# A change to a kernel

A Trainium2 kernel in raw Bass. Each change is traced through the code before it is run; then its result is given, and at the end why.

## The inputs

From the reference program:

~~~python
D_MODEL = 1024
BATCH = 1
SEQ = 256
DEPTH = 1
ATTN_HEADS = 6
ATTN_HEAD_DIM = 64
ATTN_WIDTH = ATTN_HEADS * ATTN_HEAD_DIM
MOBA_BLOCK = 256
MOBA_TOPK = 3
MOBA_QUERY_CHUNK = 64
SSD_HEADS = 6
SSD_HEAD_DIM = 64
SSD_WIDTH = SSD_HEADS * SSD_HEAD_DIM
SSD_GROUPS = 2
SSD_STATE = 128
SSD_CONV = 4
SSD_CHUNK = 128
XBC_WIDTH = SSD_WIDTH + 2 * SSD_GROUPS * SSD_STATE
POOL_WINDOWS = (2, 4, 8, 16)
POOL_GROUPS = len(POOL_WINDOWS)
POOL_GROUP_DIM = 64
POOL_WIDTH = POOL_GROUPS * POOL_GROUP_DIM
MIX_WIDTH = ATTN_WIDTH + SSD_WIDTH + POOL_WIDTH
IN_PROJ_WIDTH = 3 * ATTN_WIDTH + SSD_WIDTH + XBC_WIDTH + SSD_HEADS + POOL_WIDTH
FFN_HIDDEN = ((8 * D_MODEL // 3 + 255) // 256) * 256
NORM_EPS = 1e-6
NEG_INF = -1e30
CTX_LEN = 256
GRID_W = 64
N_HEADS = 8
HEAD_DIM = 64
D_ATTN = N_HEADS * 2 * HEAD_DIM
D_HYENA = D_MODEL
SHORT_CONV = 3
FILTER_EMB = 33
FILTER_ORDER = 64
DECAY_TARGET = 1e-2
FAST_DECAY_PCT = 0.3
SLOW_DECAY_PCT = 1.5
D_FF = 2816
ROPE_THETA = 10000.0
def setup_inputs(seed=0):
    out = dict(first_inputs(seed))
    for name, value in second_inputs(seed + 1).items():
        if name != "x":
            out[name + "_2"] = value
    return out
def setup_inputs(seed=0):
    import zlib
    import numpy as np
    out = dict(_drawn_inputs(seed))
    spreads = {}
    factors = {'conv_b': 3.688,
     'b_ada_2': 3.528,
     'norm_g_2': 4.758,
     'hy_conv_b_2': 8.0,
     'filt_b1_2': 6.502,
     'filt_b2_2': 5.885,
     'filt_b3_2': 4.794,
     'filt_freq_2': 8.0,
     'lambda_k1_2': 8.0,
     'subln_g_2': 8.0}
    for name, (base, spread) in spreads.items():
        noise = np.random.default_rng([zlib.crc32(name.encode()), seed]).standard_normal(out[name].shape)
        drawn = base * np.exp(spread * noise) if base else spread * noise
        out[name] = jnp.asarray(drawn.astype(out[name].dtype))
    for name, factor in factors.items():
        out[name] = (out[name] * factor).astype(out[name].dtype)
    return out
~~~

## The kernel

This version passes the check below. Parts that the changes do not touch are left out, as marked.

~~~python
from contextlib import ExitStack
import numpy as np
import concourse.bass as bass
from concourse import mybir
F32 = mybir.dt.float32
F32R = mybir.dt.float32r
ALU = mybir.AluOpType
ACT = mybir.ActivationFunctionType
AX = mybir.AxisListType
P = 128
D = 1024
KD = D // P
T = 256
FH = 2816
KH = FH // P
RAW = 5
HL = 3
BANKS = 4
# ... lines 19 to 21 left out
NT1 = 3
# ... lines 23 to 62 left out
    axis, half, i = p // 32 % 2, p // 16 % 2, p % 16
# ... lines 64 to 90 left out
    return dict(consts=c, rcount=rcount, rope=rope, dft=dft, filt_z=zt, decay=np.ascontiguousarray(decay))
# ... lines 92 to 97 left out
TURNS = {
    "sq": dict(mix1=8, ffn1=4, pre2c=8, pre2x=8, post2=16, rows2=8, rows3=4),
    "acc": dict(ffn1=2, pre2c=7, pre2x=4, post2=8, rows2=4, rows3=2),
# ... lines 101 to 110 stand in the diff
SQX, SQG, PARTX, ROOTX, INVX, TMPX = 106, 110, 114, 118, 122, 126
# ... lines 112 to 119 left out
SUM, ROOT, PART, INV = 96, 108, 114, 120
SHIFT3 = 126
NORMED3 = 18
# ... lines 123 to 128 stand in the diff
KORD = (0, 1, 4, 5, 2, 6, 3, 7)
LACED = [(n, k) for k in range(3) for n in range(2)] + [(2, 0), (2, 1), (2, 2)] \
    + [(n, k) for k in (3, 4) for n in range(3)] + [(n, k) for n in range(3) for k in (5, 6, 7)]
def since(kind, m):
    turns = list(TURNS[kind])
    return sum(TURNS[kind][t] for t in turns[:turns.index(m)])
class Slab:
    def __init__(self, name, j, src, at, kt, cols, k0, first, last, bank, oc):
        self.name, self.j, self.src, self.at, self.kt, self.cols = name, j, src, at, kt, cols
        self.k0, self.first, self.last, self.bank, self.oc = k0, first, last, bank, oc
def stage_slabs(name, n=KD, cols=T, src=None, at=0, down=False, banks=(0, 1, 2, 3)):
    src = src or ("in2" if name in IN2 else name)
    at = IN2.get(name, at)
    if down:
        return [Slab(name, 3 * oc + part, src, 3 * oc + part, PARTS[part], cols, 8 * part, part == 0,
                     part == 2, banks[oc % len(banks)], oc) for oc in range(KD) for part in range(3)]
    if name == "v2":
        return [Slab(name, j, src, at + j, KD, cols, 0, True, True, None, j) for j in range(n)]
    return [Slab(name, j, src, at + j, KD, cols, 0, True, True, banks[j % len(banks)], j)
            for j in range(n)]
# ... lines 149 to 155 left out
def plan():
    st = {"in1": stage_slabs("in1", N_IN1 - 1, banks=(0, 1))}
    for x in st["in1"]:
        x.j += 1
        x.bank = IN_BANKS[x.j]
# ... lines 161 to 170 left out
    st["v2"] = stage_slabs("v2", cols=2 * T)
    for name in WOVEN[:-1]:
        st[name] = stage_slabs(name, banks=(0, 1))
# ... lines 174 to 180 stand in the diff
    work = []
    for name in ("in1", "out1", "up1", "down1", "up2", "down2"):
# ... lines 183 to 193 left out
    for j in range(3, 43):
        more = 1 if n < N_BOTH else 2
        rides["up2", j] = list(range(n, n + more))
        n += more
# ... lines 198 to 203 stand in the diff
            ring += [("ada", n) for n in rides[x.name, x.j]]
        if x.name == "v2" or x.name in ROWS:
            x.uses = list(uses)
            if x.j % 4 == 3 if x.name == "v2" else x.last:
                uses = [n + 1 for n in uses]
# ... lines 209 to 216 left out
def build(nc, d, out):
    st, work, ring = plan()
    with ExitStack() as ctx:
        def keep(name, shape, dt=F32):
            return ctx.enter_context(nc.sbuf_tensor(name, shape, dt))
        def place(at, name, shape, dt=F32):
            with ExitStack() as held:
                if at:
                    held.enter_context(nc.sbuf_tensor(f"below_{name}", [P, at // 4], F32))
                return held.enter_context(nc.sbuf_tensor(name, shape, dt))
        names = {}
        def sem(name):
            if name not in names:
                names[name] = ctx.enter_context(nc.semaphore(name))
            return names[name]
        KB = 1024
        xin = place(0, "xin", [P, KD, T])
        xr = keep("xr", [P, 2, D])
# ... lines 235 to 241 left out
        small = keep("small", [P, 256])
# ... lines 243 to 246 left out
        rinv = keep("rinv", [P, T])
# ... lines 248 to 253 left out
        nl = keep("nl", [P, KD, 2 * T], F32R)
        proj = place(0, "proj", [P, KD, 2 * T])
        ygx = place(0, "ygx", [P, 2, D])
        nh = keep("nh", [P, KD, 2 * T], F32R)
        x_, c_ = slice(0, T), slice(T, 2 * T)
# ... lines 259 to 277 left out
        sq = place(84 * KB, "sq", [P, KD, T])
# ... lines 279 to 323 left out
        xn3 = place(44 * KB, "xn3", [P, KD, T])
        parts3 = place(52 * KB, "parts3", [P, 2, KD, T], F32R)
        xtok = xr
# ... lines 327 to 332 stand in the diff
            r = 4 * n + 2 * half
# ... lines 334 to 345 left out
        ps = ctx.enter_context(nc.psum_tensor("ps", [P, 8, 512], F32))
# ... lines 347 to 351 left out
        ones, ident, tri = cc("ones", P), cc("ident", P), cc("tri", P)
        STAT = 4
# ... lines 354 to 360 stand in the diff
        def hidden(x, q, half):
            return H[:, :, q, half, :] if x.name == "up2" else H[:, 0, q, half, :]
        def streams(ap):
            return ap.rearrange("p (s n) -> p s n", s=2)
        def gate_tile(x, q):
# ... lines 366 to 371 stand in the diff
            q = {"pre2": 0, "mod2": 3, "pre3": 6}[m[:4]]
# ... lines 373 to 405 left out
        def _(pool):
# ... lines 407 to 409 left out
            def step(ins):
                nonlocal n
                n += 1
                ins.then_inc(sem("pool_step"), 1)
                pool.wait_ge(sem("pool_step"), n)
            def gather(m, tiles, to, per=1):
                for k in range(1, TURNS["acc"][m] + 1):
                    pool.wait_ge(sem("sq"), since("sq", m) + per * (k + 1))
# ... lines 418 to 423 left out
            pool.wait_ge(sem("nh"), since("nh", "mix1") + KD)
            pool.wait_ge(sem("nl"), since("nl", "mix1") + KD)
            pool.wait_ge(sem("sq"), since("sq", "mix1") + KD)
# ... lines 427 to 453 left out
                    .then_inc(sem("xg_pool"), 1)
# ... lines 455 to 457 left out
            pool.wait_ge(sem("nl"), since("nl", "ffn1") + TURNS["nl"]["ffn1"])
# ... lines 459 to 471 left out
            pool.wait_ge(sem("xg"), since("xg", "pre2c") + KD)
# ... lines 473 to 513 left out
            pool.wait_ge(bank_free[3], st["down2"][-1].uses[3] + 1)
            for m, k in enumerate((kre, kim)):
                for half in range(2):
                    w = slice(half * 512, half * 512 + 512)
# ... lines 518 to 525 stand in the diff
                    .then_inc(sem("u_ready"), 1)
            for g in range(4):
# ... lines 528 to 535 left out
                if ft:
                    pool.wait_ge(sem("re_summed"), g + 1)
                    pool.wait_ge(sem("yf_ready"), g + 1)
# ... lines 539 to 555 stand in the diff
            act.dma_start(first[:, :], d["params"][:, 0:FIRST]).then_inc(sem("par_landed"), 16)
            def split(s):
                if s >= len(work):
                    return
                x = work[s]
                r, h, n = x.g % RAW, s % HL, x.kt * P
                act.wait_ge(raw_landed[r], 16 * (x.g // RAW) + 16)
                if s >= HL:
                    act.wait_ge(slab_used, s - HL + 1)
                act.activation(hi[:, h, 0:n], raw[:, r, 0:n], ACT.Copy).then_inc(hi_done, 1)
# ... lines 566 to 569 left out
            def up(x):
                q, base = x.j // 2, PAIRS[x.name]
                if normed3(x):
# ... lines 573 to 579 left out
                        act.activation(sg[:, q % 2, 0:T], sg[:, q % 2, 0:T], ACT.Silu).then_inc(sem("gate_open"), 1)
# ... lines 581 to 587 stand in the diff
                       .then_inc(sem("gate_open"), 1)
                elif x.j % 2 == 0:
# ... lines 590 to 594 left out
                    act.activation(sg[:, q % 2, 0:x.cols], got(x), ACT.Silu)\
                       .then_inc(bank_free[x.bank], 1)
# ... lines 597 to 603 stand in the diff
                prime(1, ACT.Silu)
                for x in st[name]:
# ... lines 606 to 612 stand in the diff
                act.wait_ge(sem("xg"), since("xg", m) + k + 1)
                act.activation(nh[:, k, cols], src[:, k, :], ACT.Identity, bias=shift_of(m, k)).then_inc(sem("nh"), 1)
            def row_square(m, n, col, src, to=None):
                if n >= (2 if to is None else 1):
                    act.wait_ge(sem("sq"), since("sq", m) + n - (1 if to is None else 0))
                act.activation(squares[:, n % 2, :] if to is None else to, src, ACT.Square,
                               accum_out=small[:, col:col + 1]).then_inc(sem("sq"), 1)
            def row_root(m, n, parts, squared, col, part, to):
                act.wait_ge(sem("acc"), since("acc", m) + parts)
                act.wait_ge(sem("sq"), since("sq", m) + squared)
                act.activation(small[:, to:to + 1], small[:, col:col + 1], ACT.Sqrt,
                               scale=1.0 / D, bias=small[:, part:part + 1]).then_inc(sem("root"), 1)
            def bank_done(x, b, done):
                if b < 3:
                    act.wait_ge(sem("rows_done"), done + b + 1)
                else:
                    act.wait_ge(slab_used, x.s + 1)
            def pieces_rounded(m, between):
                if m == "pre3":
# ... lines 632 to 638 stand in the diff
                       .then_inc(sem("nh"), 1)
                    if between and n == 1:
                        between()
            def square(m, k, src, scale=1.0):
                act.activation(sq[:, k, :], src, ACT.Square, scale=scale).then_inc(sem("sq"), 1)
# ... lines 644 to 654 left out
                   .then_inc(sem("nh"), 1)
# ... lines 656 to 670 left out
                    act.wait_ge(sem("nmax_ready"), 2 * t + qt + 1)
# ... lines 672 to 687 left out
            for x in st["in1"]:
# ... lines 689 to 709 left out
                if 1 <= p <= 7:
                    j = p - 1
                    act.wait_ge(sem("u1_done"), p + 1)
                    act.activation(cT[:, j, :], u1[:, XBC1 + j, :], ACT.Identity,
                                   scale=pc("conv_w", 21 + j), bias=pc("conv_b", j))\
# ... lines 715 to 721 stand in the diff
                    act.wait_ge(sem("dt_made"), 5)
                    act.activation(CE[:, 0:2, :], ps[:, 3, 256:512].rearrange("p (a n) -> p a n", a=2),
                                   ACT.Exp).then_inc(sem("ce_exp"), 1)
                    act.activation(CE[:, 2:6, :], ps[:, 6, :].rearrange("p (a n) -> p a n", a=4),
                                   ACT.Exp).then_inc(sem("ce_exp"), 1)
# ... lines 727 to 810 left out
                    act.activation(sqc[:, k, :], ctxT[:, k, :], ACT.Square).then_inc(sem("sq"), 1)
# ... lines 812 to 835 left out
                    act.wait_ge(sem("xg_pool"), 2 + b + 1)
                else:
                    act.wait_ge(sem("xg"), since("xg", "pre2x") + b - 1)
# ... lines 839 to 854 left out
                act.wait_ge(sem("piece_made"), since("piece_made", "pre2x") + k // 2 + 1)
                act.activation(nh[:, k, x_], ps[:, 4 + k // 2, k % 2 * T:k % 2 * T + T], ACT.Identity,
                               bias=shift_of("pre2x", k)).then_inc(sem("nh"), 1)
# ... lines 858 to 860 left out
                act.wait_ge(sem("rinv"), since("rinv", "pre2x") + 3 + b // 2)
# ... lines 862 to 877 left out
                act.wait_ge(sem("rinv"), since("rinv", "post2") + NORMS2.index((1, tt)) + 1)
# ... lines 879 to 881 left out
            def operand_pair(m, n, pairs, bank, cols):
                k0, gap = pairs[n]
                act.wait_ge(sem("piece_made"), since("piece_made", m) + n + 1)
# ... lines 885 to 887 left out
                                   bias=shift_of(m, k)).then_inc(sem("xg"), 1)
                act.wait_ge(sem("xg"), since("xg", m) + 2 * n + 2)
                act.activation(nh[:, k0:k0 + gap + 1:gap, cols], xv[:, k0:k0 + gap + 1:gap, :], ACT.Copy)\
                   .then_inc(sem("nh"), 1)
# ... lines 892 to 981 left out
            for x in st["v2"]:
                if x.j % 4 != 3:
                    split(x.s + HL)
                else:
                    o = 512 * (x.j // 4)
                    for tt in range(2):
                        act.wait_ge(sem("v_done"), 3 * (x.j // 4) + tt + 1)
# ... lines 989 to 995 stand in the diff
                    act.activation(p2[:, r % 2, m, :], ps[:, 4 + m, :], ACT.Exp,
# ... lines 997 to 1012 left out
            for name in WOVEN:
                for x in st[name]:
# ... lines 1015 to 1019 left out
                    if name == "hy_v":
# ... lines 1021 to 1027 stand in the diff
                    elif name != "hy_out":
# ... lines 1029 to 1061 left out
                act.wait_ge(sem("tT_ready"), j + 1)
# ... lines 1063 to 1071 left out
            def residual_square(tt, half):
                b = 2 * tt + half
                act.wait_ge(sem("x"), since("x", "rows2") + b + 1)
                row_square("rows2", 4 + b, SUM + 4 + b, row_piece(tt, half))
            for tt in range(2):
# ... lines 1077 to 1091 stand in the diff
                split(x.s + HL)
            for b in range(4):
                bank_done(st["down3"][-1], b, 15)
# ... lines 1095 to 1102 left out
        def _(dve):
            n = 0
            def step(ins):
                nonlocal n
                n += 1
                ins.then_inc(sem("dve_step"), 1)
                return n
            def after(k):
                dve.wait_ge(sem("dve_step"), k)
# ... lines 1112 to 1124 left out
            def split(s):
                if s >= len(work):
                    return
                x = work[s]
                for m, g in x.chunks:
                    modulation(m, g)
                r, h, w = x.g % RAW, s % HL, x.kt * P
                dve.wait_ge(hi_done, s + 1)
                dve.tensor_tensor(lo[:, h, 0:w], raw[:, r, 0:w], hi[:, h, 0:w].bitcast(F32),
                                  ALU.subtract).then_inc(lo_done, 1)
            def got(x):
                return ps[:, x.bank, 0:x.cols]
# ... lines 1137 to 1143 stand in the diff
                    dve.wait_ge(sem("rinv"), since("rinv", m) + TURNS["rinv"][m])
                if normed3(x):
# ... lines 1146 to 1149 left out
                    else:
                        k = step(o)
                        dve.wait_ge(sem("gate_open"), KH + q + 1)
# ... lines 1153 to 1167 left out
                if x.name == "up3" and x.j % 2:
# ... lines 1169 to 1173 left out
                    dve.wait_ge(sem("gate_open"), KH + q + 1)
                    dve.scalar_tensor_tensor(sg[:, q % 2, x_], t, b, sg[:, q % 2, x_], ALU.add, ALU.mult)\
                       .then_inc(bank_free[x.bank], 1)
                elif x.j % 2:
# ... lines 1178 to 1181 left out
                        dve.wait_ge(bank_free[g.bank], g.use + 1)
# ... lines 1183 to 1189 stand in the diff
                    dve.tensor_tensor(hidden(x, q, 1), gate_tile(x, q), hidden(x, q, 0).bitcast(F32),
                                      ALU.subtract).then_inc(sem("hl_done"), 1)
            def reciprocal(m, to, src):
                dve.wait_ge(sem("root"), since("root", m) + 1)
                dve.reciprocal(to, src).then_inc(sem("rinv"), 1)
            def remainder(m, src, k, cols):
                dve.wait_ge(sem("nh"), since("nh", m) + k + 1)
                dve.scalar_tensor_tensor(nl[:, k, cols], src[:, k, :], shift_of(m, k), nh[:, k, cols].bitcast(F32),
                                         ALU.add, ALU.subtract).then_inc(sem("nl"), 1)
            def part(m, col, squared, to):
                dve.wait_ge(sem("sq"), since("sq", m) + squared)
                dve.tensor_scalar(small[:, to:to + 1], small[:, col:col + 1], 1.0 / D, EPS,
                                  ALU.mult, ALU.add).then_inc(sem("acc"), 1)
            def row_inverse(m, n, col, to):
                dve.wait_ge(sem("root"), since("root", m) + n + 1)
                dve.reciprocal(small[:, to:to + 1], small[:, col:col + 1]).then_inc(sem("rinv"), 1)
            def piece(t, b):
                return t[:, b // 2, b % 2 * 512:b % 2 * 512 + 512]
            def bank_done(x, b, done):
                if b < 3:
                    dve.wait_ge(sem("rows_done"), done + b + 1)
                else:
                    dve.wait_ge(slab_used, x.s + 1)
# ... lines 1213 to 1219 left out
            def times_row(x, b, to, row):
                dve.wait_ge(bank_free[b], x.uses[b] + 1)
                dve.tensor_tensor(piece(to, b), piece(xr, b), row[:, b % 2 * 512:b % 2 * 512 + 512], ALU.mult)\
                   .then_inc(sem("xg"), 1)
            def diagonal(m, n, tt, col):
                dve.wait_ge(sem("rinv"), since("rinv", m) + n)
                dve.tensor_scalar(diag[:, tt, :], ident, small[:, col:col + 1], None, ALU.mult)\
                   .then_inc(sem("diag_ready"), 1)
            def piece_remainders(m):
                first = since("nh", m)
                if m == "pre3":
                    first += 1
# ... lines 1232 to 1238 stand in the diff
                                      ps[:, bank, 0:kn * P].rearrange("p (k n) -> p k n", k=kn),
                                      nh[:, k0:k0 + kn, tk].bitcast(F32), ALU.subtract).then_inc(sem("nl"), 1)
# ... lines 1241 to 1255 left out
                dve.wait_ge(sem("nh"), since("nh", "mix1") + k + 1)
                dve.scalar_tensor_tensor(nl[:, k, x_], xin[:, k, :], pc("norm_mix", k),
                                         nh[:, k, x_].bitcast(F32), ALU.mult, ALU.subtract)\
                   .then_inc(sem("nl"), 1)
# ... lines 1260 to 1268 left out
                dve.wait_ge(sem("sq"), since("sq", "mix1") + 2 * m + 2)
# ... lines 1270 to 1283 left out
            def conv_taps(j):
                src = u1[:, XBC1 + j, :]
# ... lines 1286 to 1303 left out
                       .then_inc(sem("nmax_ready"), 1)
# ... lines 1305 to 1328 left out
            for x in st["in1"]:
# ... lines 1330 to 1347 left out
                    dve.wait_ge(sem("rinv"), since("rinv", "mix1") + 1)
# ... lines 1349 to 1362 left out
                if p == 2:
# ... lines 1364 to 1367 left out
                    after(k)
                    dve.wait_ge(sem("a_ready"), 1)
# ... lines 1370 to 1376 stand in the diff
                if p == 8:
# ... lines 1378 to 1503 left out
                    dve.wait_ge(sem("rinv"), since("rinv", "pre2c") + 1)
                if 10 <= x.j < 18:
                    k = x.j - 10
                    dve.scalar_tensor_tensor(xgc[:, k, :], ctxT[:, k, :], gain_of("pre2c", k), ric[:, :],
                                             ALU.mult, ALU.mult).then_inc(sem("xg"), 1)
# ... lines 1509 to 1519 left out
                dve.wait_ge(sem("sq"), since("sq", "pre2x") + 4 * tt + 3)
# ... lines 1521 to 1526 left out
                dve.wait_ge(sem("rinv"), since("rinv", "pre2x") + b // 2 + 1)
                if b < 2:
                    dve.wait_ge(sem("xg_pool"), 2 + b + 1)
                else:
                    dve.wait_ge(sem("xg"), since("xg", "pre2x") + b - 1)
                dve.scalar_tensor_tensor(piece(xs1, b), piece(xgf, b), small[:, INVX + b // 2:INVX + b // 2 + 1],
                                         row_pre2[:, b % 2 * 512:b % 2 * 512 + 512], ALU.mult, ALU.mult)\
                   .then_inc(sem("xg"), 1)
# ... lines 1535 to 1548 left out
                dve.wait_ge(sem("nh"), since("nh", "pre2x") + (k | 1) + 1)
                dve.scalar_tensor_tensor(nl[:, k, x_], ps[:, 4 + k // 2, k % 2 * T:k % 2 * T + T],
                                         shift_of("pre2x", k), nh[:, k, x_].bitcast(F32), ALU.add, ALU.subtract)\
                   .then_inc(sem("nl"), 1)
# ... lines 1553 to 1585 left out
                dve.wait_ge(sem("sq"), since("sq", "post2") + n + 1)
# ... lines 1587 to 1592 left out
                dve.wait_ge(sem("rinv"), since("rinv", "post2") + n + 1)
# ... lines 1594 to 1604 left out
                dve.wait_ge(sem("nh"), since("nh", m) + n + 1)
                dve.tensor_tensor(nl[:, k0:k0 + gap + 1:gap, cols], xv[:, k0:k0 + gap + 1:gap, :],
                                  nh[:, k0:k0 + gap + 1:gap, cols].bitcast(F32), ALU.subtract).then_inc(sem("nl"), 1)
# ... lines 1608 to 1669 left out
            def rotated(x):
# ... lines 1671 to 1674 left out
                part, same = rot[:, x.j % 2, 0, :], rot[:, x.j % 2, 1, :]
# ... lines 1676 to 1731 left out
            def largest(r):
                dve.wait_ge(sem("scores_ready"), NT1 + r + 1)
# ... lines 1734 to 1740 stand in the diff
                w = slice(half * 512, half * 512 + 512)
                kr, ki = kre[:, ft, w].rearrange(pair, a=2), kim[:, ft, w].rearrange(pair, a=2)
                ur, ui = (ps[:, 2 + n, :].rearrange(pair, a=2) for n in range(2))
                t0, t1 = yt[:, 0:2, :], yt[:, 2:4, :]
                dve.wait_ge(sem("uf_ready"), g + 1)
# ... lines 1746 to 1752 stand in the diff
# ... lines 1753 to 1841 left out
                   .then_inc(sem("tT_ready"), 1)
# ... lines 1843 to 1846 left out
            def gained(m, b, row, squared):
                dve.wait_ge(sem("sq"), since("sq", m) + squared)
                dve.tensor_tensor(piece(yg, b), ps[:, b, :], gain_rows[:, row, b % 2 * 512:b % 2 * 512 + 512],
                                  ALU.mult).then_inc(bank_free[b], 1)
            def added_row(m, b, n, use):
                dve.wait_ge(sem("rinv"), since("rinv", m) + n % 4 + 1)
# ... lines 1853 to 1919 stand in the diff
                    dve.scalar_tensor_tensor(parts3[:, 1, k, :], xn3[:, k, :], shift_of("pre3", k),
                                             parts3[:, 0, k, :].bitcast(F32), ALU.add, ALU.subtract)\
                       .then_inc(sem("nl"), 1)
# ... lines 1923 to 1938 left out
        def _(pe):
# ... lines 1940 to 1958 left out
                            pe.wait_ge(sem("nl"), since("nl", ready) + n // 2 + 1)
# ... lines 1960 to 1968 left out
            def dense_token_major(x):
                h, c = x.s % HL, x.j % 4
                pe.wait_ge(lo_done, x.s + 1)
                for tt in range(4):
                    if c == 0:
                        pe.wait_ge(bank_free[tt], x.uses[tt])
                    tk = slice(tt * P, tt * P + P)
# ... lines 1976 to 2009 left out
                        m.then_inc(sem("rows_done"), 1)
# ... lines 2011 to 2024 left out
                        m.then_inc(sem("rows_done"), 1)
            def hidden_rows(stream):
                def operand(k, tt):
                    tk = slice(tt % 2 * P, tt % 2 * P + P)
# ... lines 2029 to 2031 left out
            def normed(cols):
                def operand(k, tt):
                    tk = slice(cols.start + tt * P, cols.start + tt * P + P)
                    return nh[:, k, tk], nl[:, k, tk]
                return operand
            def hidden_ready(name):
# ... lines 2038 to 2045 stand in the diff
                        pe.wait_ge(sem("xg"), gains + k0 // 4 + 1)
                    else:
                        pe.wait_ge(sem("xg_pool"), pooled + k0 // 4 + 1)
                    for j in range(kn):
                        k = (k0 + j) * P
                        o = pe.transpose(ps[:, bank, j * P:j * P + P], xgr[:, tt, k:k + P], ident)
                    o.then_inc(sem("piece_made"), 1)
            def inverse_rows(diags):
                pe.wait_ge(sem("diag_ready"), diags + 2)
                for tt in range(2):
                    o = mm(ps[:, 7, tt * P:tt * P + P], ones, diag[:, tt, :], start=True, stop=True)
                o.then_inc(sem("stat"), 1)
            def fed(st_up, m):
                for x in st_up:
                    begin(x)
                    if normed3(x):
                        if x.j == NORMED3:
                            pe.wait_ge(sem("nl"), since("nl", "norm3") + KD)
# ... lines 2064 to 2070 left out
                        yield x
# ... lines 2072 to 2078 stand in the diff
            def gathered(m, acc, o):
# ... lines 2080 to 2121 left out
            def unread_products(n, bank, left, right):
                for _ in range(n):
                    mm(ps[:, bank, 0:right.shape[-1]], left, right, start=True, stop=True)
# ... lines 2125 to 2146 left out
                        pe.wait_ge(sem("nl"), since("nl", "mix1") + k + 1)
# ... lines 2148 to 2156 left out
            for x in st["in1"]:
# ... lines 2158 to 2202 left out
                if p == 11:
# ... lines 2204 to 2206 left out
                    for tt in range(2):
                        for j in range(NT1):
                            o = pe.transpose(ps[:, TURNED_IN[tt], j * P:j * P + P], cT[:, j, tt * P:tt * P + P],
                                             ident)
                    o.then_inc(sem("ssd_made"), 1)
# ... lines 2212 to 2218 stand in the diff
                if p == 12:
# ... lines 2220 to 2304 left out
                    gathered("pre2c", ric[:, :], ps[:, 5, 0:T]).then_inc(sem("stat"), 1)
# ... lines 2306 to 2331 left out
                        pe.wait_ge(sem("xg"), since("xg", "pre2x") + 2 + 2 * tt + k // 4 + 1)
# ... lines 2333 to 2335 left out
                        o.then_inc(sem("piece_made"), 1)
            pe.wait_ge(sem("nl"), since("nl", "pre2c") + KD)
# ... lines 2338 to 2350 left out
                    pe.wait_ge(sem("nl"), since("nl", "pre2x") + k + 1)
# ... lines 2352 to 2389 left out
            def turn_pair(m, n, pairs, src, bank, free):
                k0, gap = pairs[n]
                if free:
                    pe.wait_ge(sem("xg"), since("xg", m) + free)
# ... lines 2394 to 2399 left out
                o.then_inc(sem("piece_made"), 1)
# ... lines 2401 to 2480 left out
            def spectrum(g):
# ... lines 2482 to 2485 left out
                for kind in range(2):
                    for tt in range(2):
                        o = mm(ps[:, 2 + kind, :], dft[:, 4 * kind + 2 * tt + ft, :], ut_half(tt, half),
# ... lines 2489 to 2495 stand in the diff
                    pe.wait_ge(sem("yhy_ready"), j - 1)
# ... lines 2497 to 2537 left out
            for x in st["o2"][:-2]:
# ... lines 2539 to 2548 stand in the diff
def slabs_of(w):
# ... lines 2550 to 2558 left out
def kernel(**inputs):
# ... lines 2560 to 2601 left out
    arrays = dict(
# ... lines 2603 to 2608 left out
        up2=pair_slabs(g["w_ff_in_2"][0, 0]), down2=(g["w_ff_out_2"][0, 0].reshape(KH // 2, 2, P, 2, 512)
                                                     .transpose(3, 0, 2, 1, 4).reshape(KH, P, D)),
        up3=pair_slabs(g["w_ff_in_2"][0, 1]), down3=g["w_ff_out_2"][0, 1].reshape(KH, P, D),
        in2=w_in2, hy_out=slabs_of(g["w_hy_out_2"][0]), da_out=slabs_of(g["w_da_out_2"][0]),
        o2=g["w_o_2"][0].reshape(KD, P, D), filt_w4=np.ascontiguousarray(
# ... lines 2614 to 2621 left out
~~~

## The check

Each version is built for the chip and then run in the instruction-level simulator with its race detector on. The run must end, and the outputs must be finite and agree with the reference within bounds. A version can fail by a data race, a semaphore race, a deadlock, NaN or inf, wrong values, a read of memory that it has not written, or a refusal by the build. The simulator fills memory that was never written with NaN and refuses most reads of bytes that still belong to an earlier tile.

## Change 1, to the kernel above

~~~diff
--- before.py
+++ after.py
@@ -101,10 +101,10 @@
     "stat": dict(mix1=1, ffn1=1, pre2c=1, pre3=1),
     "root": dict(mix1=1, ffn1=2, pre2c=1, pre2x=4, post2=8, rows2=4, rows3=2),
     "rinv": dict(mix1=1, ffn1=3, pre2c=1, pre2x=4, post2=8, rows2=5, rows3=2),
-    "xg": dict(ffn1=2, pre2c=8, pre2x=6, mod2x=8, mod2c=8, rows2=2, norm3=5),
-    "nh": dict(mix1=8, ffn1=6, pre2c=8, pre2x=8, mod2x=4, mod2c=4, pre3=7, norm3=8),
-    "nl": dict(mix1=8, ffn1=6, pre2c=8, pre2x=8, mod2x=4, mod2c=4, pre3=7, norm3=8),
-    "piece_made": dict(ffn1=6, pre2x=4, mod2x=4, mod2c=4, pre3=6),
+    "xg": dict(ffn1=2, pre2c=8, pre2x=6, mod2x=8, mod2c=8, rows2=4, norm3=4),
+    "nh": dict(mix1=8, ffn1=6, pre2c=8, pre2x=8, mod2x=4, mod2c=4, pre3=5, norm3=8),
+    "nl": dict(mix1=8, ffn1=6, pre2c=8, pre2x=8, mod2x=4, mod2c=4, pre3=5, norm3=8),
+    "piece_made": dict(ffn1=6, pre2x=4, mod2x=4, mod2c=4, pre3=4),
     "x": dict(final1=4, post2=8, rows2=4, rows3=5),
 }
 SQ1, PART1, ROOT1, INV1 = 96, 100, 102, 104
@@ -123,6 +123,10 @@
 OUT_PARTS = ((0, 0, 512), (0, 512, 512), (1, 0, 512), (1, 512, 256), (1, 768, 256))
 PIECES = ((4, 0, 4, 0), (6, 0, 2, 1), (7, 2, 2, 1), (5, 4, 4, 0), (3, 4, 2, 1), (2, 6, 2, 1))
 PIECES_OF_PAIR = (2, 3, 5, 6)
+PIECES3 = ((4, 0, 4, 0), (5, 4, 4, 0), (6, 0, 4, 1), (7, 4, 4, 1))
+PIECES3_OF_PAIR = (3, 3, 4, 4)
+BANKS3 = (4, 5, 6, 0, 1, 2)
+SPLIT3 = 3
 SPECTRA_BANKS, BY_SCALAR = (5, 6, 1, 3, 5, 6, 1, 3), (4, 5)
 SPECTRUM_AT = (10, 12, 14, 16)
 GATE_AT = (0, 1, 4, 5, 2, 3, 6, 7)
@@ -174,7 +178,7 @@
     for name in ("hy_out", "da_out"):
         st[name] = stage_slabs(name)
     st["o2"] = row_slabs_of("o2", KD)
-    st["up3"] = stage_slabs("up3", 2 * KH, cols=T + 2)
+    st["up3"] = stage_slabs("up3", 2 * KH, cols=T + 2, banks=BANKS3)
     for x in st["up3"][NORMED3:]:
         x.cols = 2 * T
     st["down3"] = row_slabs_of("down3", KH)
@@ -198,6 +202,8 @@
     uses, ring, w = [0] * 8, [], 0
     for s, x in enumerate(work):
         x.s, x.g = s, len(ring)
+        if x is st["up3"][0]:
+            uses[4:7] = [0] * 3
         ring.append(("weights", x))
         x.chunks = []
         if (x.name, x.j) in rides:
@@ -327,6 +333,8 @@
         gain_rows = place(70 * KB, "gain_rows", [P, 3, D])
         yg = place(92 * KB, "yg", [P, 2, D])
         xgr = place(0, "xgr", [P, 2, D])
+        yp = place(8 * KB, "yp", [P, 2, D])
+        gg = place(16 * KB, "gg", [P, D])
         squares = place(100 * KB, "squares", [P, 2, 512])
         diag = place(105 * KB, "diag", [P, 2, P])
         def halves(x, n, half):
@@ -354,7 +362,7 @@
         raw_landed = [sem(f"raw_landed{r}") for r in range(RAW)]
         hi_done, lo_done, slab_used = sem("hi_done"), sem("lo_done"), sem("slab_used")
         ada_used = sem("ada_used")
-        bank_free = [sem(f"bank_free{b}") for b in range(BANKS)]
+        bank_free = [sem(f"bank_free{b}") for b in range(max(BANKS, *BANKS3) + 1)]
         block = ctx.enter_context(nc.Block())
         PAIRS = {"up1": 0, "up2": KH, "up3": 2 * KH}
         STREAMS = ("x", "c")
@@ -366,6 +374,10 @@
             return streams(sg[:, q % 2, :]) if x.name == "up2" else sg[:, q % 2, 0:T]
         def normed3(x):
             return x.name == "up3" and x.j >= NORMED3
+        def split_behind(x):
+            return x.name != "up3" or x.j >= SPLIT3
+        def pieces_of(m):
+            return PIECES3 if m == "pre3" else PIECES
         def left_of(x):
             return sg[:, x.j // 2 % 2, x.j % 2 * T:x.j % 2 * T + T]
         def shift_of(m, k):
@@ -518,8 +530,8 @@
                     even, odd, spare = k[:, 0, w], k[:, 1, w], yt[:, 0:2, :].rearrange("p a n -> p (a n)")
                     step(pool.tensor_tensor(spare, even, odd, ALU.add))
                     step(pool.tensor_tensor(odd, even, odd, ALU.subtract))
-                    pool.tensor_copy(even, spare).then_inc(sem("kernel_folded"), 1)
-                    pool.wait_ge(sem("kernel_folded"), 2 * m + half + 1)
+                    pool.tensor_copy(even, spare).then_inc(sem("folded"), 1)
+                    pool.wait_ge(sem("folded"), 2 * m + half + 1)
             for x in st["hy_v"]:
                 pool.wait_ge(bank_free[x.bank], x.use + 1)
                 pool.tensor_tensor(u[:, x.j, :], u[:, x.j, :], cvt[:, x.j % 4, :], ALU.mult)\
@@ -539,17 +551,19 @@
                     for m, y in enumerate((proj, spec_im)):
                         low, high = halves(y, 0, half), halves(y, 1, half)
                         pool.tensor_tensor(ut_half(m, half), low, high, ALU.add).then_inc(sem("folded"), 1)
-                        pool.wait_ge(sem("folded"), 4 * half + 2 * m + 1)
+                        pool.wait_ge(sem("folded"), 4 + 4 * half + 2 * m + 1)
                         pool.tensor_tensor(high, low, high, ALU.subtract).then_inc(sem("folded"), 1)
             pool.wait_ge(sem("o2_ready"), 2 * HEADS2)
             pool.dma_start(gain_rows[:, :, :].rearrange("p n d -> p (n d)"),
                            gain_flat[3 * D:6 * D].unsqueeze(0).broadcast_to([P, 3 * D]))\
                 .then_inc(sem("gain_rows_landed"), 16)
             pool.wait_ge(sem("gain_rows_landed"), 112)
-            for b in range(2):
-                w = slice(b * 512, b * 512 + 512)
-                pool.wait_ge(sem("x"), since("x", "rows2") + b + 1)
-                pool.tensor_tensor(xgr[:, 0, w], xr[:, 0, w], gain_rows[:, 1, w], ALU.mult)\
+            pool.wait_ge(sem("tT_ready"), KD)
+            pool.tensor_tensor(gg[:, :], gain_rows[:, 0, :], gain_rows[:, 1, :], ALU.mult).then_inc(sem("xg_pool"), 1)
+            pool.wait_ge(sem("x"), since("x", "rows2"))
+            for b in range(4):
+                w = slice(b % 2 * 512, b % 2 * 512 + 512)
+                pool.tensor_tensor(xgr[:, b // 2, w], xr[:, b // 2, w], gain_rows[:, 1, w], ALU.mult)\
                     .then_inc(sem("xg_pool"), 1)
         @block.scalar
         def _(act):
@@ -581,7 +595,8 @@
                     else:
                         act.activation(hidden(x, q, 0), gate_tile(x, q), ACT.Copy).then_inc(sem("hh_done"), 1)
                 elif x.name != "up2" and x.j % 2 == 0:
-                    split(x.s + HL)
+                    if split_behind(x):
+                        split(x.s + HL)
                     act.wait_ge(bank_free[x.bank], x.use + 1)
                     act.activation(sg[:, q % 2, 0:T], sg[:, q % 2, 0:T], ACT.Silu,
                                    bias=0.0 if x.name == "up1" else small[:, SHIFT3 + q % 2:SHIFT3 + q % 2 + 1])\
@@ -597,7 +612,8 @@
                     if q:
                         split(x.s + HL)
                 else:
-                    split(x.s + HL)
+                    if split_behind(x):
+                        split(x.s + HL)
                     act.wait_ge(bank_free[x.bank], x.use + 1)
                     act.activation(hidden(x, q, 0), gate_tile(x, q), ACT.Copy).then_inc(sem("hh_done"), 1)
             def feed(name):
@@ -606,7 +622,7 @@
                     up(x)
                     if name == "up3" and 6 <= x.j < 6 + KD:
                         k = x.j - 6
-                        act.wait_ge(sem("xg"), since("xg", "norm3") + (3, 4, 5, 5)[k // 2])
+                        act.wait_ge(sem("xg"), since("xg", "norm3") + k // 2 + 1)
                         act.activation(parts3[:, 0, k, :], xn3[:, k, :], ACT.Identity, bias=shift_of("pre3", k))\
                            .then_inc(sem("nh"), 1)
             def rounded(m, src, k, cols):
@@ -632,7 +648,7 @@
                     act.wait_ge(slab_used, st["o2"][-1].s + 1)
                     act.activation(nh[:, :, T:T + 2], mod[:, 6 * KD:7 * KD, 0:1].broadcast_to([P, KD, 2]), ACT.Copy)\
                        .then_inc(sem("nh"), 1)
-                for n, (bank, k0, kn, tt) in enumerate(PIECES):
+                for n, (bank, k0, kn, tt) in enumerate(pieces_of(m)):
                     act.wait_ge(sem("piece_made"), since("piece_made", m) + n + 1)
                     act.activation(nh[:, k0:k0 + kn, tt * P:tt * P + P],
                                    ps[:, bank, 0:kn * P].rearrange("p (k n) -> p k n", k=kn), ACT.Copy)\
@@ -715,7 +731,7 @@
                        .then_inc(sem("conv_mid"), 1)
                 if p == 6:
                     act.wait_ge(sem("lam_dots"), 1)
-                    act.activation(small[:, 82:84], small[:, 82:84], ACT.Exp).then_inc(sem("lam_exp"), 1)
+                    act.activation(small[:, 82:84], small[:, 82:84], ACT.Exp).then_inc(sem("a_ready"), 1)
                 if p == 7:
                     act.wait_ge(sem("dte_arg"), 1)
                     act.activation(small[:, 64:70], small[:, 64:70], ACT.Exp).then_inc(sem("dte_ready"), 1)
@@ -989,7 +1005,7 @@
                         act.activation(V[:, tt, o:o + 512], ps[:, tt, :], ACT.Copy).then_inc(bank_free[tt], 1)
                     split(x.s + HL)
             def exponentials(r):
-                act.wait_ge(sem("nmax2_ready"), r + 1)
+                act.wait_ge(sem("nmax_ready"), 2 * NT1 + r + 1)
                 if r >= 2:
                     act.wait_ge(sem("pt2_ready"), r - 1)
                 for m in range(2):
@@ -1021,7 +1037,7 @@
                         if x.j >= 4:
                             act.wait_ge(sem("u_ready"), x.j - 3)
                         elif x.j == 0:
-                            act.wait_ge(sem("kernel_folded"), 4)
+                            act.wait_ge(sem("folded"), 4)
                         conv_middle(x, cvt[:, x.j % 4, :], None)
                     elif name == "hy_x0":
                         conv_middle(x, x0[:, x.j, :], None)
@@ -1077,15 +1093,17 @@
                 output_square(tt, 0)
                 output_square(tt, 1)
                 row_root("rows2", tt, tt + 1, 2 * tt + 2, SUM + 2 * tt + 1, PART + tt, ROOT + tt)
+            pieces_rounded("pre3", lambda: split(st["o2"][-2].s + HL))
+            split(st["o2"][-1].s + HL)
             residual_square(0, 0)
-            split(st["o2"][-2].s + HL)
-            pieces_rounded("pre3", None)
-            split(st["o2"][-1].s + HL)
             residual_square(0, 1)
             row_root("rows2", 2, 3, 6, SUM + 5, PART + 2, ROOT + 2)
+            split(st["up3"][0].s + HL)
+            split(st["up3"][1].s + HL)
             residual_square(1, 0)
             residual_square(1, 1)
             row_root("rows2", 3, 4, 8, SUM + 7, PART + 3, ROOT + 3)
+            split(st["up3"][2].s + HL)
             feed("up3")
             prime(0, ACT.Sqrt)
             for x in st["down3"]:
@@ -1137,7 +1155,8 @@
             def up(x):
                 q, base = x.j // 2, PAIRS[x.name]
                 if x.name != "up2" and x.j == 0:
-                    split(x.s + HL)
+                    if split_behind(x):
+                        split(x.s + HL)
                     dve.wait_ge(sem("stat"), since("stat", {"up1": "ffn1", "up3": "pre3"}[x.name]) + 1)
                     dve.tensor_copy(rinv[:, :], ps[:, 7, 0:T]).then_inc(sem("rinv"), 1)
                     m = {"up1": "ffn1", "up3": "rows2"}[x.name]
@@ -1183,7 +1202,7 @@
                     dve.wait_ge(slab_used, x.s + 1)
                     dve.tensor_tensor(sg[:, q % 2, 0:x.cols], sg[:, q % 2, 0:x.cols], got(x), ALU.mult)\
                        .then_inc(bank_free[x.bank], 1)
-                if x.name == "up2" or x.j:
+                if x.name == "up2" or x.j and split_behind(x):
                     split(x.s + HL)
                 if x.j % 2:
                     dve.wait_ge(sem("hh_done"), base + q + 1)
@@ -1232,7 +1251,7 @@
                     dve.wait_ge(sem("nh"), first)
                     dve.tensor_tensor(nl[:, :, T:T + 2], mod[:, 6 * KD:7 * KD, 0:1].broadcast_to([P, KD, 2]),
                                       nh[:, :, T:T + 2].bitcast(F32), ALU.subtract).then_inc(sem("nl"), 1)
-                for n, (bank, k0, kn, tt) in enumerate(PIECES):
+                for n, (bank, k0, kn, tt) in enumerate(pieces_of(m)):
                     tk = slice(tt * P, tt * P + P)
                     dve.wait_ge(sem("nh"), first + n + 1)
                     dve.tensor_tensor(nl[:, k0:k0 + kn, tk],
@@ -1370,7 +1389,7 @@
                     dve.tensor_scalar(dtA[0:6, 1, :], dtA[0:6, 0, :], small[0:6, 0:1], -1.0, ALU.mult,
                                       ALU.mult).then_inc(sem("dtA_ready"), 1)
                 if p == 7:
-                    dve.wait_ge(sem("lam_exp"), 1)
+                    dve.wait_ge(sem("a_ready"), 2)
                     k = step(dve.tensor_tensor(small[:, 85:86], small[:, 83:84], small[:, 82:83], ALU.subtract))
                     after(k)
                     step(dve.tensor_scalar(small[:, 86:87], small[:, 85:86], LAM_INIT, None, ALU.subtract))
@@ -1734,7 +1753,7 @@
                 o = 228 + 2 * (r % 2)
                 after(step(dve.tensor_reduce(small[:, o:o + 2], ps[:, 4:6, :], AX.X, ALU.max)))
                 dve.tensor_scalar(small[:, 96 + 2 * r:98 + 2 * r], small[:, o:o + 2], -0.125, None,
-                                  ALU.mult).then_inc(sem("nmax2_ready"), 1)
+                                  ALU.mult).then_inc(sem("nmax_ready"), 1)
             def spectrum(g):
                 half, ft = g // 2, g % 2
                 pair = "p (a n) -> p a n"
@@ -1746,7 +1765,7 @@
                 if g:
                     dve.wait_ge(sem("re_summed"), g)
                 else:
-                    dve.wait_ge(sem("kernel_folded"), 4)
+                    dve.wait_ge(sem("folded"), 4)
                 step(dve.tensor_tensor(t0, kr, ur, ALU.mult))
                 dve.tensor_tensor(t1, ki, ui, ALU.mult).then_inc(sem("re_products"), 1)
                 after(n)
@@ -1853,67 +1872,60 @@
                 dve.wait_ge(bank_free[b], use)
                 dve.scalar_tensor_tensor(piece(xr, b), piece(yg, b), small[:, INV + n:INV + n + 1],
                                          piece(xr, b), ALU.mult, ALU.add).then_inc(sem("x"), 1)
-            def next_gain(b):
-                dve.wait_ge(sem("x"), since("x", "rows2") + b + 1)
-                dve.tensor_tensor(piece(xgr, b), piece(xr, b), gain_rows[:, 1, b % 2 * 512:b % 2 * 512 + 512],
-                                  ALU.mult).then_inc(sem("xg"), 1)
+            def both_gains(b):
+                bank_done(st["o2"][-1], b, 12)
+                dve.tensor_tensor(piece(yp, b), ps[:, b, :], gg[:, b % 2 * 512:b % 2 * 512 + 512], ALU.mult)\
+                   .then_inc(sem("xg"), 1)
             dve.wait_ge(sem("gain_rows_landed"), 112)
             for x in st["o2"][:-2]:
                 split(x.s + HL)
             free = [n + 1 for n in st["o2"][0].uses]
+            dve.wait_ge(sem("xg_pool"), 5)
             part("rows2", SUM, 1, PART)
+            both_gains(0)
+            both_gains(1)
+            row_inverse("rows2", 0, ROOT, INV)
+            diagonal("rows2", 1, 0, INV)
+            both_gains(2)
+            part("rows2", SUM + 2, 3, PART + 1)
+            both_gains(3)
+            row_inverse("rows2", 1, ROOT + 1, INV + 1)
+            diagonal("rows2", 2, 1, INV + 1)
+            piece_remainders("pre3")
+            split(st["o2"][-2].s + HL)
+            split(st["o2"][-1].s + HL)
             gained("rows2", 0, 0, 1)
             gained("rows2", 1, 0, 2)
-            row_inverse("rows2", 0, ROOT, INV)
             added_row("rows2", 0, 0, free[0])
             added_row("rows2", 1, 0, free[1])
-            part("rows2", SUM + 2, 3, PART + 1)
+            part("rows2", SUM + 4, 5, PART + 2)
+            split(st["up3"][0].s + HL)
             gained("rows2", 2, 0, 3)
             gained("rows2", 3, 0, 4)
-            row_inverse("rows2", 1, ROOT + 1, INV + 1)
             added_row("rows2", 2, 1, free[2])
             added_row("rows2", 3, 1, free[3])
-            next_gain(2)
-            next_gain(3)
-            piece_remainders("pre3")
-            part("rows2", SUM + 4, 5, PART + 2)
-            split(st["o2"][-2].s + HL)
-            split(st["o2"][-1].s + HL)
+            split(st["up3"][1].s + HL)
             row_inverse("rows2", 2, ROOT + 2, INV + 2)
             diagonal("rows2", 3, 0, INV + 2)
             part("rows2", SUM + 6, 7, PART + 3)
             row_inverse("rows2", 3, ROOT + 3, INV + 3)
             diagonal("rows2", 4, 1, INV + 3)
-            def normed_piece(bank, k0, kn, tt):
-                tk = slice(tt * P, tt * P + P)
-                by = rinv[:, tk].unsqueeze(1).broadcast_to([P, kn, P])
-                if bank in (4, 5, 6):
-                    src = ps[:, bank, 0:kn * P].rearrange("p (k n) -> p k n", k=kn)
-                else:
-                    src = xn3[:, k0:k0 + kn, tk]
-                dve.tensor_tensor(xn3[:, k0:k0 + kn, tk], src, by, ALU.mult).then_inc(sem("xg"), 1)
-            def summed_piece(k0, kn):
-                w = (slice(k0, k0 + kn), slice(P, T))
-                return step(dve.tensor_tensor(xn3[:, w[0], w[1]], nh[:, w[0], w[1]].bitcast(F32),
-                                              nl[:, w[0], w[1]].bitcast(F32), ALU.add))
+            split(st["up3"][2].s + HL)
+            def summed_pair(pair):
+                w = slice(2 * pair, 2 * pair + 2)
+                return step(dve.tensor_tensor(xn3[:, w, :], nh[:, w, x_].bitcast(F32), nl[:, w, x_].bitcast(F32), ALU.add))
+            def normed_pair(pair):
+                w = slice(2 * pair, 2 * pair + 2)
+                dve.tensor_tensor(xn3[:, w, :], xn3[:, w, :], rinv[:, :].unsqueeze(1).broadcast_to([P, 2, T]),
+                                  ALU.mult).then_inc(sem("xg"), 1)
             summed = 0
             for x in st["up3"]:
                 up(x)
-                if x.j == 2:
-                    normed_piece(4, 0, 4, 0)
-                if x.j == 3:
-                    normed_piece(5, 4, 4, 0)
-                if x.j == 4:
-                    normed_piece(6, 0, 2, 1)
-                    summed = summed_piece(2, 2)
-                if x.j == 5:
+                if 4 <= x.j < 12 and x.j % 2 == 0:
+                    summed = summed_pair(x.j // 2 - 2)
+                if 4 <= x.j < 12 and x.j % 2:
                     after(summed)
-                    normed_piece(7, 2, 2, 1)
-                if x.j == 6:
-                    summed = summed_piece(4, 4)
-                if x.j == 7:
-                    after(summed)
-                    normed_piece(3, 4, 4, 1)
+                    normed_pair(x.j // 2 - 2)
                 if 8 <= x.j < 8 + KD:
                     k = x.j - 8
                     dve.wait_ge(sem("nh"), since("nh", "norm3") + k + 1)
@@ -2038,8 +2050,6 @@
                 return lambda k: pe.wait_ge(sem("hl_done"), PAIRS[name] + k + 1)
             def turned_rows(m, gains, pooled, tail):
                 for n, (bank, k0, kn, tt) in enumerate(PIECES):
-                    if m == "pre3" and n < 2:
-                        unread_products((6, 9)[n], 5, ident, ones)
                     if bank < 4:
                         pe.wait_ge(bank_free[bank], tail.uses[bank] + 1)
                     if tt:
@@ -2072,7 +2082,8 @@
                         continue
                     for k in range(KD):
                         if x.j == 0 and k % 2 == 0:
-                            pe.wait_ge(sem("nl"), since("nl", m) + PIECES_OF_PAIR[k // 2] + (m == "pre3"))
+                            n = 1 + PIECES3_OF_PAIR[k // 2] if m == "pre3" else PIECES_OF_PAIR[k // 2]
+                            pe.wait_ge(sem("nl"), since("nl", m) + n)
                         o = products(x, k, nh[:, k, 0:x.cols], nl[:, k, 0:x.cols], k == 0, k == KD - 1)
                     o.then_inc(slab_used, 1)
                     yield x
@@ -2212,7 +2223,7 @@
                 if p == 11:
                     pe.wait_ge(sem("cT_ready"), 2)
                     pe.wait_ge(sem("dte_arg"), 1)
-                    pe.wait_ge(sem("lam_exp"), 1)
+                    pe.wait_ge(sem("a_ready"), 2)
                     for g in range(2):
                         o = pe.transpose(ps[:, STAT, g * P:g * P + P], cT[:, 3 + g, 0:P], ident)
                     o.then_inc(sem("ssd_made"), 1)
@@ -2489,7 +2500,7 @@
                                start=(tt == 0), stop=(tt == 1))
                 o.then_inc(sem("uf_ready"), 1)
             def inverse(j):
-                pe.wait_ge(sem("folded"), 4 * (j // 4) + 4)
+                pe.wait_ge(sem("folded"), 4 + 4 * (j // 4) + 4)
                 if j == 0:
                     pe.wait_ge(sem("im_products"), 4)
                 if j >= 2:
@@ -2539,10 +2550,26 @@
                 row_slab(x, normed(c_), t_ready)
             row_tail(st["o2"][-2:], normed(c_), t_ready)
             pe.wait_ge(sem("o_lo"), KD)
-            turned_rows("pre3", since("xg", "rows2"), 4, st["o2"][-1])
+            def residual_rows(tt):
+                pe.wait_ge(sem("xg_pool"), 5 + 2 * tt + 2)
+                for bank, k0, kn, t in PIECES3[2 * tt:2 * tt + 2]:
+                    for j in range(kn):
+                        k = (k0 + j) * P
+                        mm(ps[:, bank, j * P:j * P + P], xgr[:, tt, k:k + P], ident, start=True, stop=False)
+            def output_rows(tt):
+                pe.wait_ge(sem("diag_ready"), 2 + tt + 1)
+                for n, (bank, k0, kn, t) in enumerate(PIECES3[2 * tt:2 * tt + 2]):
+                    pe.wait_ge(sem("xg"), since("xg", "rows2") + 2 * tt + n + 1)
+                    for j in range(kn):
+                        k = (k0 + j) * P
+                        o = mm(ps[:, bank, j * P:j * P + P], yp[:, tt, k:k + P], diag[:, tt, :], start=False, stop=True)
+                    o.then_inc(sem("piece_made"), 1)
+            for tt in range(2):
+                residual_rows(tt)
+                output_rows(tt)
             for x in fed(st["up3"], "pre3"):
-                if x.j == 1:
-                    inverse_rows(2)
+                if x.j == 3:
+                    inverse_rows(4)
             for x in st["down3"][:-2]:
                 row_slab(x, hidden_rows(0), hidden_ready("up3"))
             row_tail(st["down3"][-2:], hidden_rows(0), hidden_ready("up3"))
~~~

### Trace

1. Hunks in order.
 - Turn counts: `xg` rows2 2→4 and norm3 5→4; `nh` and `nl` pre3 7→5; `piece_made` pre3 6→4.
 - New `PIECES3`, `PIECES3_OF_PAIR`, `BANKS3`, `SPLIT3`.
 - `up3` cycles banks 4,5,6,0,1,2; `uses[4:7]` is zeroed at its first slab.
 - New SBUF `yp` (8 KiB at 8 KiB) and `gg` (4 KiB at 16 KiB).
 - `bank_free` grows to seven semaphores.
 - Helpers `split_behind` and `pieces_of`.
 - `kernel_folded` merges into `folded`, `lam_exp` into `a_ready`, `nmax2_ready` into `nmax_ready`.
 - Pool makes `gg` and four `xgr` pieces on `xg_pool`.
 - Scalar: pieces and splits move ahead of the residual squares.
 - Vector: `both_gains`, earlier diagonals, splits moved, `summed_pair`/`normed_pair` for `xn3`.
 - PE: `residual_rows` and `output_rows` replace `turned_rows("pre3", ...)`; `inverse_rows(4)` comes at `x.j == 3`.

2. Merged semaphores. Pool folds 2×2 times, so `folded` reaches 4, then 2 increments for each of 2 `m` and 2 halves. Its own wait `4 + 4 * half + 2 * m + 1` gives 5, 7, 9, 11, each the value just after the sum. `inverse` waits 8 for j=0 and 12 for j=4. Pool issues both sets, and each fold is waited for. `nmax_ready` base 2*NT1 = 6 matches t=0..2, qt=0..1. `a_ready` asks for 2 after the Exp at p==6. Its first producer is in left-out lines, though Vector waits for 1 at p == 2, well before that. Nothing printed breaks these three.

3. Pool to Vector and PE. `xg_pool` stood at 4 before (the old call passed `pooled` = 4). `gg` makes 5, the pieces 6 to 9. `dve.wait_ge(sem("xg_pool"), 5)` covers `gg`; `5 + 2 * tt + 2` gives 7 and 9, covering both halves of `xgr[:, tt]`. Could `added_row` overwrite `xr` under Pool's reads? It follows `piece_remainders`, which needs all four pieces, hence `xg_pool` 9. Ordered.

4. Bytes. `xgr` occupies 0–8 KiB, `yp` 8–16 and `gg` 16–20 of the same base, so they are disjoint. `gg` waits for `tT_ready` at KD. Which earlier tensors lie at 8–20 KiB is partly left out; no printed line shows a live one.

5. Diagonals. `diag_ready` is 2 before rows2. `diagonal("rows2", 1, 0, INV)` makes 3, the next 4; `output_rows(tt)` waits 3 then 4. The later pair makes 5 and 6, and `inverse_rows(4)` waits 6. Can the second write of `diag[:, 0, :]` overtake PE's read? Vector reaches it only after the pieces it subtracts from have been made, so PE is finished.

6. Slabs and deadlock. Vector at `up3` j=0 waits for `stat`, which PE gives after j=3. PE j=3 needs slab `up3[3]`; it is split by `split(st["up3"][0].s + HL)`, before `feed` on Scalar and before the loop on Vector. `split(st["up3"][2].s + HL)` covers slab 5. Bank 0 at j=3 is freed by `gained("rows2", 0, 0, 1)`, also earlier. Banks 4, 5 and 6 begin at use 0; PE waits `nl` base+4 (shift plus three pieces) before k=0 and base+5 before k=4. Bank 7 is rewritten only at j=3. No cycle.

7. norm3. `summed_pair` runs at j=4,6,8,10 and `normed_pair` at 5,7,9,11. Scalar's k=0 at j=6 waits for pair 1, k=2 at j=8 for pair 2, k=7 at j=13 for pair 4. Vector's remainders run at j=8..15 and PE asks for all at j=18. `xg` gets 4 increments, as counted.

8. PSUM readers. Does Vector's `both_gains(1)` share bank 1 with Scalar? It waits only for `rows_done` 14. `part("rows2", SUM, 1, PART)` before it gives `sq` ≥ 1, which orders the square of bank 0 alone. The old `gained` took a `sq` count per bank. The Trainium skill's PSUM page says ScalarE and VectorE reading one bank × quadrant together collide. `output_square`'s body is left out, so its operand is inferred; if it reads `ps[:, b, :]`, banks 1, 2 and 3 have unordered reads. This stays an open risk.

9. The new accumulation, bank 4, tt=0. `residual_rows(0)` issues, for j=0..3, `mm(ps[:, bank, j * P:j * P + P], xgr[:, tt, k:k + P], ident, start=True, stop=False)`. These are four groups in disjoint 128-column runs of one 512-column bank, all on the same 128 partitions, and all four are open at once. `output_rows(0)` then adds `yp` times `diag` with `start=False`.

10. Written bits by hand. The PSUM page states that a `first_mm` matmul clears the bits of its whole 2 KiB bank on the quadrants written, leaving the data.
 - j=0: clear all, set columns 0–127.
 - j=1: clear all, set 128–255.
 - j=2: clear all, set 256–383.
 - j=3: clear all, set 384–511.
 At the end only columns 384–511 carry bits. In `output_rows`, j=0 meets clear bits at 0–127 and overwrites; j=1 and j=2 do likewise. Only j=3 accumulates.

11. Does a line restore the bits? Between the loops PE waits for `diag_ready` and `xg`; bank 5's group touches another bank. Vector and Scalar writes would not set bits, and none occurs here. `mm`'s body is left out, but the printed `start`/`stop` use at `start=(tt == 0), stop=(tt == 1)` shows it carries the group flags. Banks 5, 6 and 7 repeat the pattern.

12. Effect. The pieces should be residual·gain plus normed output·gain. For k=0,1,2,4,5,6 the residual term vanishes on both token halves; k=3 and k=7 are right. These go into `nh`/`nl`, then `up3`, and through `summed_pair` into `xn3`. `rinv` is still computed from the full residual `xr`. Six eighths of the last feed-forward's input are therefore finite but wrong, too much for a tolerance.

13. Operands otherwise: `yp` and `diag` are fp32 SBUF, `ps` outputs are 128 fp32 columns within a bank, and `both_gains` has one PSUM and one SBUF input. Legal.

14. Weighing. By the PSUM page's rule, the lost residual follows on every schedule from printed lines alone. The possible ACT/DVE bank conflict in step 8 would be met earlier if the detector reports reads against reads, but it rests on an unseen operand. The forecast is wrong values, with a bank conflict the chief alternative.

Verdict before the run: it gives wrong values (chance of passing: 10 in 100).

### Result

The version failed with a data race.

~~~text
PsumBankConflict: PSUM bank conflict (core 0): Activation READ(ps) and the earlier DVE READ(ps) both use PSUM bank 1, partitions 0-31, and nothing orders them: the earlier instruction is DVE instruction #1084 and engine Activation is only synchronized with DVE instructions through #1080.
Prior Instruction I-5373 : DVE TensorTensor wait:S[rows_done]>=14 out=[dt.float32@yp_set+512:[[2048, 128], [1, 512]]] in=[dt.float32@ps_set+512:[[4096, 128], [1, 512]], dt.float32@gg_set+512:[[1024, 128], [1, 512]]] op=AluOpType.mult  update:S[xg]++1
Current Instruction I-2698 : ACT Activation wait:S[rows_done]>=14 out=[dt.float32@squares_set+512:[[1024, 128], [1, 512]], dt.float32@small_set+97:[[256, 128], [1, 1]]] in=[dt.float32@ps_set+512:[[4096, 128], [1, 512]], 0, 1, 0] func=ActivationFunctionType.Square  update:S[sq]++1
~~~

## Trying a fix

Step 8: ACT I-2698 (`sq`) and DVE I-5373 (`xg`) read `ps+512`, bank 1, after `rows_done>=14`; ACT knows DVE only through #1080, not #1084. `both_gains` needs `gained`'s per-bank `sq` wait. Steps 9 to 12's separate fault is mended with `start=(j == 0)`.

~~~diff
--- before.py
+++ after.py
@@ -1874,4 +1874,5 @@
                                          piece(xr, b), ALU.mult, ALU.add).then_inc(sem("x"), 1)
             def both_gains(b):
+                dve.wait_ge(sem("sq"), since("sq", "rows2") + b + 1)
                 bank_done(st["o2"][-1], b, 12)
                 dve.tensor_tensor(piece(yp, b), ps[:, b, :], gg[:, b % 2 * 512:b % 2 * 512 + 512], ALU.mult)\
@@ -2556,5 +2557,5 @@
                     for j in range(kn):
                         k = (k0 + j) * P
-                        mm(ps[:, bank, j * P:j * P + P], xgr[:, tt, k:k + P], ident, start=True, stop=False)
+                        mm(ps[:, bank, j * P:j * P + P], xgr[:, tt, k:k + P], ident, start=(j == 0), stop=False)
             def output_rows(tt):
                 pe.wait_ge(sem("diag_ready"), 2 + tt + 1)
~~~

Square b now precedes `both_gains(b)` on banks 0 to 3. No cycle appears: `row_root` 0 needs only the earlier `part`, and squares 3 and 4 precede `row_root` 1. One clear per bank lets later residual products overwrite and every output product accumulate. Remaining risks are a left-out reader of the reused bytes at 8 to 20 KiB and the unseen `mm` body. A pass is likelier than not. Chance of passing: 77 in 100.

The patched version stopped with an error in the simulator.

~~~text
RuntimeError: I-12730: start=False matmul into ps outside an open accumulation group in that PSUM bank (none started, already stopped, or the data belongs to another group): missing start=True?
~~~

### A second try, on top of the first

The run shows that the first try's accumulation patch fell short. No bank conflict is reported, though the stop may precede the later reads, so the `sq` wait stays. The message names a `start=False` matmul, I-12730, into `ps` outside an open group, without its operands. With `start=(j == 0)`, bank 4 has one start, then `start=False` residual products for j=1 to 3; next, `output_rows` carries `stop=True` at j=0, so its j=1 comes after a stop. The second place likely fits the message. Likely a repair must open, add to and close each 128-column run before the next one starts. Issuing the residual product with `start=True` and at once its output product with `stop=True` does so, and a later clear then finds only finished sums. Banks 5, 6 and 7 share the loop.

~~~diff
--- before.py
+++ after.py
@@ -2552,11 +2552,6 @@
             row_tail(st["o2"][-2:], normed(c_), t_ready)
             pe.wait_ge(sem("o_lo"), KD)
-            def residual_rows(tt):
+            def summed_rows(tt):
                 pe.wait_ge(sem("xg_pool"), 5 + 2 * tt + 2)
-                for bank, k0, kn, t in PIECES3[2 * tt:2 * tt + 2]:
-                    for j in range(kn):
-                        k = (k0 + j) * P
-                        mm(ps[:, bank, j * P:j * P + P], xgr[:, tt, k:k + P], ident, start=(j == 0), stop=False)
-            def output_rows(tt):
                 pe.wait_ge(sem("diag_ready"), 2 + tt + 1)
                 for n, (bank, k0, kn, t) in enumerate(PIECES3[2 * tt:2 * tt + 2]):
@@ -2564,9 +2559,9 @@
                     for j in range(kn):
                         k = (k0 + j) * P
+                        mm(ps[:, bank, j * P:j * P + P], xgr[:, tt, k:k + P], ident, start=True, stop=False)
                         o = mm(ps[:, bank, j * P:j * P + P], yp[:, tt, k:k + P], diag[:, tt, :], start=False, stop=True)
                     o.then_inc(sem("piece_made"), 1)
             for tt in range(2):
-                residual_rows(tt)
-                output_rows(tt)
+                summed_rows(tt)
             for x in fed(st["up3"], "pre3"):
                 if x.j == 3:
~~~

Each 128-column group now holds exactly two adjacent matmuls, so no `start=False` product meets a closed or foreign group, and no clear falls inside an open sum. All waits and the four `piece_made` increments remain; residual products merely wait for `diag_ready` and `xg` too, whose producers do not depend on them. A hidden fault in later reads or in the bytes under `yp` and `gg` remains possible, but a pass is likely. Chance of passing: 85 in 100.

The patched version passed the check.

The run confirms that the patched version passes the check; it was not run on a chip. The patch cures the fault. The group hunk was never run without the `sq` wait. Residual products now also wait for `diag_ready` and `xg`, so their earlier start is given up. The first try's "needs only the earlier `part`" is false: `row_root` 0 also waits for two `sq` increments, which Scalar's own earlier squares give, so no cycle follows. The second try's "must" is too strict: by the PSUM page's rule, one clear by the first matmul issued in a bank and quadrant also serves sums in disjoint columns.

## Why change 1 failed

The deciding rule is on the Trainium skill's PSUM page: two engines on one bank and quadrant collide, reads against reads included. Before the change, `gained` was the Vector reader, and its wait on `sq` with counts 1 to 4 kept each read behind that bank's square. On a chip the page reports `PSUM_COLLISION` and wrong data for such readers, so harm follows whenever the two reads overlap.

The accumulation has a rule of its own. A matmul with `start=True` clears the written bits of its whole bank on the quadrants it writes, so a sum still open there loses its earlier term. The simulator's check asks for more than correct bits: in this kernel a `start=False` matmul must also fall inside an open group.

The trace in hindsight. Step 8 found the cause, the missing `sq` wait and the right banks, then left it "an open risk". Step 14 ranked it second because of "an unseen operand" and doubt "if the detector reports reads against reads". The PSUM page that step 8 had just cited counts such reads as a collision on the chip. The operand had printed evidence for it: `gained` waited on `sq` just before reading `ps[:, b, :]`, a wait with little purpose unless the squares read those banks. `output_square`'s body is not printed, so that was a strong inference; the message then showed the operand for bank 1, and for the other banks it remains inferred.

Step 14 also let certainty decide the ranking, although a reported conflict comes before any output is compared, as the step itself half saw with "would be met earlier".

The arithmetic of steps 9 to 12 agrees with the PSUM page, but no run showed the four open starts as wrong values. The second message came from the first try's own grouping. The patched version finishes each 128-column sum before the next start.

To carry over. When a change lets a second engine read or write the same bank and quadrant of PSUM, check that some wait orders the two accesses against each other; a shared wait on the matmul that filled the bank does not. When a new reader comes in ahead of an old one without its wait, ask which access that wait was holding off. Where several sums share a bank and quadrant, check that no start falls between the terms of an open one.
